# A change to a kernel

A Trainium2 kernel in Tile. Each change is traced through the code before it is run; then its result is given, and at the end why.

## The inputs

From the reference program:

~~~python
D_MODEL = 1024
BATCH = 1
SEQ = 4096
DEPTH = 1
MIX_WIDTH = D_MODEL
CONV_WIDTH = MIX_WIDTH // 2
ATTN_HEADS = 8
HEAD_DIM = (MIX_WIDTH - CONV_WIDTH) // ATTN_HEADS
ATTN_WIDTH = ATTN_HEADS * HEAD_DIM
CONV_K = 3
DILATED_CONFIGS = ((128, 1), (512, 4), (2048, 16))
Q_BLOCK = 128
NUM_BUCKETS = 32
MAX_DISTANCE = 1024
EPS = 1e-6
NEG = -1e30
kernel_name = "hybrid_shortconv_dilated_attn_block"
_drawn_inputs = setup_inputs
def setup_inputs(seed: int = 0) -> dict:
    key = jax.random.key(seed)
    ks = jax.random.split(key, 9)
    proj_cols = 4 * CONV_WIDTH + 4 * ATTN_WIDTH
    x = jax.random.normal(ks[0], (BATCH, SEQ, D_MODEL), jnp.float32)
    norm_w = 1.0 + 0.05 * jax.random.normal(ks[1], (D_MODEL,), jnp.float32)
    w_in = jax.random.normal(ks[2], (D_MODEL, proj_cols), jnp.float32) * D_MODEL ** -0.5
    conv_w = jax.random.normal(ks[3], (CONV_K, CONV_WIDTH), jnp.float32) * CONV_K ** -0.5
    conv_b = 0.01 * jax.random.normal(ks[4], (CONV_WIDTH,), jnp.float32)
    q_norm_w = 1.0 + 0.05 * jax.random.normal(ks[5], (HEAD_DIM,), jnp.float32)
    k_norm_w = 1.0 + 0.05 * jax.random.normal(ks[6], (HEAD_DIM,), jnp.float32)
    rel_bias = 0.5 * jax.random.normal(ks[7], (NUM_BUCKETS, ATTN_HEADS), jnp.float32)
    w_out = jax.random.normal(ks[8], (MIX_WIDTH, D_MODEL), jnp.float32) * MIX_WIDTH ** -0.5
    return {"x": x, "norm_w": norm_w, "w_in": w_in, "conv_w": conv_w, "conv_b": conv_b,
            "q_norm_w": q_norm_w, "k_norm_w": k_norm_w, "rel_bias": rel_bias, "w_out": w_out}
def setup_inputs(seed=0):
    import zlib
    import numpy as np
    out = dict(_drawn_inputs(seed))
    spreads = {}
    factors = {'conv_b': 8.0, 'q_norm_w': 8.0, 'k_norm_w': 8.0, 'rel_bias': 3.227}
    for name, (base, spread) in spreads.items():
        noise = np.random.default_rng([zlib.crc32(name.encode()), seed]).standard_normal(out[name].shape)
        drawn = base * np.exp(spread * noise) if base else spread * noise
        out[name] = __import__('jax').numpy.asarray(drawn.astype(out[name].dtype))
    for name, factor in factors.items():
        out[name] = (out[name] * factor).astype(out[name].dtype)
    return out
~~~

## The kernel

This version passes the check below.

~~~python
import math
from contextlib import ExitStack
import concourse.bass as bass
import concourse.tile as tile
from concourse import mybir
from concourse._compat import with_exitstack
import concourse._compat as _compat
def _warn_once_fixed(msg, *args, **kwargs):
    kwargs.pop("level", None)
_compat.warn_once_per_call_stack = _warn_once_fixed
_compat.log.warn_once_per_call_stack = _warn_once_fixed
F32 = mybir.dt.float32
F32R = mybir.dt.float32r
F16 = mybir.dt.float16
I32 = mybir.dt.int32
AF = mybir.ActivationFunctionType
OP = mybir.AluOpType
AX = mybir.AxisListType
PSUM = bass.MemoryType.PSUM
DRAM = bass.MemoryType.DRAM
S = 4096
D = 1024
WC = 4 * D
H = 8
DH = 64
KT = D // 128
NT = S // 128
DILS = (1, 4, 16)
HALF = 64
NBK = 32
EPS = 1e-6
RW = 2 * (DH + 2)
P_SCALE = 16384.0
V_SCALE = 1024.0
QK_SCALE = 1024.0
BIG = 3.0e38
VEC = 383
AHEAD = 8
F1 = 17
JOIN0 = (2, 3)
WO = (10, 1)
def dap(t, off, dims):
    return bass.AP(tensor=t.tensor, offset=t.offset + off, ap=[list(d) for d in dims])
@with_exitstack
def tile_hybrid_block(
    ctx: ExitStack,
    tc: tile.TileContext,
    x: bass.AP,
    norm_w: bass.AP,
    w_in: bass.AP,
    conv_w: bass.AP,
    conv_b: bass.AP,
    q_norm_w: bass.AP,
    k_norm_w: bass.AP,
    rel_bias: bass.AP,
    w_out: bass.AP,
    onehot: bass.AP,
    out: bass.AP,
):
    nc = tc.nc
    ctx.enter_context(tc.manual_schedule())
    xf = x.rearrange("b s d -> (b s) d")
    of = out.rearrange("b s d -> (b s) d")
    dram = ctx.enter_context(tc.tile_pool(name="dram", bufs=1, space=DRAM))
    hT_d = [dram.tile([128, KT, 256], F32, name=f"hT{c}") for c in range(16)]
    q_d = dram.tile([S, H, 128], F16, name="q_d")
    k_d = dram.tile([S, H, 192], F16, name="k_d")
    v_d = dram.tile([S, H, 128], F16, name="v_d")
    sz_d = dram.tile([S, 512], F32, name="sz_d")
    y_d = dram.tile([4, 128, S], F32, name="y_d")
    o_d0 = [dram.tile([S // 4, 4, RW], F32, name=f"o_d0_{i}") for i in range(4)]
    o_d = [None] + [dram.tile([S, 4, RW], F32, name=f"o_d{g}") for g in (1, 2)]
    def o_rows(g, t):
        rows = o_d[g][t * 128:(t + 1) * 128] if g else o_d0[t // 8][t % 8 * 128:(t % 8 + 1) * 128]
        return rows.rearrange("p a e -> p (a e)")
    vec_d = dram.tile([H, 3, VEC], F32, name="vec_d")
    bv_d = dram.tile([H, 3, 128, VEC], F32, name="bv_d")
    consts = ctx.enter_context(tc.tile_pool(name="consts", bufs=1))
    wpool = ctx.enter_context(tc.tile_pool(name="wpool", bufs=1))
    stage = [None]
    def bank(n, shape, dt=F32):
        return ps.tile(shape, dt, name=f"bank{n % 8}")
    identf = consts.tile([128, 128], F32, name="identf")
    ident16 = consts.tile([128, 128], F16, name="ident16")
    alpha = consts.tile([128, 1], F32, name="alpha")
    cvec = consts.tile([128, DH], F32, name="cvec")
    cw = consts.tile([128, 4, 4], F32, name="cw")
    wh = [wpool.tile([128, 512], F32R, name=f"wh{i}") for i in range(16)]
    wl = [wpool.tile([128, 512], F32R, name=f"wl{i}") for i in range(16)]
    hbh, hbl = [None, None], [None, None]
    def h_tiles(i):
        hbh[i] = wpool.tile([128, KT, 256], F32R, name=f"hbh{i}")
        hbl[i] = wpool.tile([128, KT, 256], F32R, name=f"hbl{i}")
    h_tiles(0)
    def split(hi, lo, src, hi_eng, lo_eng):
        if len(hi.shape) == 3 and len(src.shape) == 2:
            src = src.rearrange("p (a b) -> p a b", a=hi.shape[1])
        if hi_eng is nc.scalar:
            nc.scalar.activation(hi, src, AF.Copy)
        else:
            hi_eng.tensor_copy(hi, src)
        lo_eng.tensor_tensor(lo, src, hi.bitcast(F32), op=OP.subtract)
    def stage_in(src):
        st = stage[0].tile([128, 512], F32, name="wst")
        nc.sync.dma_start(st if len(src.ap) == 2 else st.rearrange("p (a b) -> p a b", a=src.ap[1][1]), src)
        return st
    def w_tasks(pieces, ahead=3):
        got = {}
        def dma(n):
            got[n] = stage_in(pieces[n][2])
        def spl(n):
            hi, lo, _, he, le = pieces[n]
            split(hi, lo, got.pop(n), he, le)
        tasks = [lambda n=n: dma(n) for n in range(ahead)]
        for n in range(len(pieces)):
            tasks.append(lambda n=n: spl(n))
            if n + ahead < len(pieces):
                tasks.append(lambda n=n: dma(n + ahead))
        return tasks
    def spaced(tasks, first, gap):
        out = tasks[:4] + [lambda: None] * first
        for n, task in enumerate(tasks[4:]):
            out.append(task)
            if n % 2 or n > 7:
                out += [lambda: None] * gap
        return out
    def run_tasks(tasks, n=None):
        for _ in range(len(tasks) if n is None else min(n, len(tasks))):
            tasks.pop(0)()
    def conv_w_pieces(sweep, g):
        pieces = []
        for kt in range(KT):
            src = dap(w_in, kt * 128 * WC + (2 * sweep + g) * 128, [[WC, 128], [512, 4], [1, 128]])
            pieces.append((wh[g * 8 + kt], wl[g * 8 + kt], src,
                           *((nc.scalar, nc.gpsimd if kt % 2 else nc.vector) if sweep == 0 else (nc.scalar if kt % 2 else nc.vector, nc.gpsimd))))
        return pieces
    def w_out_pieces(g):
        pieces = []
        for i in range(8 * g, 8 * g + 8):
            kt, j = i // 2, i % 2
            src = w_out[kt * 128:(kt + 1) * 128, j * 512:(j + 1) * 512]
            pieces.append((wh[i], wl[i], src, nc.scalar, nc.gpsimd if i % 2 else nc.vector))
        return pieces
    phA = ExitStack()
    stage[0] = phA.enter_context(tc.tile_pool(name="stageA", bufs=4))
    pa = phA.enter_context(tc.tile_pool(name="pa", bufs=1))
    ps = ctx.enter_context(tc.tile_pool(name="ps", bufs=1, space=PSUM))
    wh2 = [pa.tile([128, 512], F32R, name=f"wh2_{i}") for i in range(16)]
    wl2 = [pa.tile([128, 512], F32R, name=f"wl2_{i}") for i in range(16)]
    vinv = pa.tile([128, 512], F32, name="vinv")
    mhalf = pa.tile([128, H], F32, name="mhalf")
    nc.vector.memset(mhalf, -0.5)
    XT = {}
    def load_x(t):
        XT[t] = pa.tile([128, D], F32, name="xt", bufs=2)
        nc.sync.dma_start(XT[t], xf[t * 128:(t + 1) * 128, :])
    load_x(0)
    nwc = pa.tile([128, KT], F32, name="nwc")
    nc.sync.dma_start(nwc, dap(norm_w, 0, [[1, 128], [128, KT]]))
    load_x(1)
    jp = pa.tile([128, 128], I32, name="wk", bufs=3)
    nc.gpsimd.iota(jp, pattern=[[1, 128]], base=0, channel_multiplier=-1)
    nc.vector.tensor_scalar(identf, jp, 0.0, None, op0=OP.is_equal)
    nc.vector.tensor_copy(ident16, identf)
    ones = pa.tile([128, 128], F32R, name="ones")
    nc.vector.tensor_scalar(ones, jp, 0.0, 1.0, op0=OP.mult, op1=OP.add)
    def w_in_piece(cg, kt):
        return w_in[kt * 128:(kt + 1) * 128, cg * 512:(cg + 1) * 512]
    def rsqrt1(ss, n, scale, tag):
        ms = pa.tile([128, n], F32, name="rs_m" + tag, bufs=4)
        r0 = pa.tile([128, n], F32, name="rs_r" + tag, bufs=4)
        nc.vector.tensor_scalar(ms, ss, scale, EPS, op0=OP.mult, op1=OP.add)
        nc.gpsimd.tensor_tensor(r0, ms, mhalf[:, :n], op=OP.pow)
        return ms, r0
    def rsqrt2(rs, mul):
        ms, r0 = rs
        tt = pa.tile(ms.shape, F32, name=f"rs_t{ms.shape[1]}", bufs=2)
        nc.vector.tensor_tensor(tt, r0, r0, op=OP.mult)
        nc.vector.tensor_tensor(tt, tt, ms, op=OP.mult)
        nc.vector.tensor_scalar(tt, tt, -0.5 * mul, 1.5 * mul, op0=OP.mult, op1=OP.add)
        nc.vector.tensor_tensor(r0, r0, tt, op=OP.mult)
        return r0
    HT = {}
    RX = {}
    def stats1(t):
        sq = pa.tile([128, D], F16, name="xsq")
        ss = pa.tile([128, 1], F32, name="ssx", bufs=2)
        nc.scalar.activation(sq, XT[t], AF.Square, accum_out=ss)
        RX[t] = rsqrt1(ss, 1, 1.0 / D, "x")
    def stats2(t):
        nc.vector.tensor_scalar(XT[t], XT[t], rsqrt2(RX.pop(t), 1.0), None, op0=OP.mult)
    def x_transpose(t, b0=4, eng=nc.gpsimd):
        half = slice((t % 2) * 128, (t % 2) * 128 + 128)
        hi, lo = hbh[(t // 2) % 2][:, :, half], hbl[(t // 2) % 2][:, :, half]
        hs = []
        for g in range(2):
            p = bank(b0 + g, [128, 4, 128])
            h32 = pa.tile([128, 4, 128], F32, name="h32", bufs=3)
            for k in range(4):
                kt = 4 * g + k
                nc.tensor.transpose(p[:, k, :], XT[t][:, kt * 128:(kt + 1) * 128], identf)
            s = slice(4 * g, 4 * g + 4)
            nc.vector.tensor_tensor(h32, p, nwc[:, s, None].to_broadcast([128, 4, 128]), op=OP.mult)
            hs.append((h32, s))
        for h32, s in hs:
            nc.scalar.activation(hi[:, s], h32, AF.Copy)
            eng.tensor_tensor(lo[:, s], h32, hi[:, s].bitcast(F32), op=OP.subtract)
            nc.sync.dma_start(hT_d[t // 2][:, s, half], h32)
        HT[t] = (hi, lo)
    def mm(ts, j, hi_w, lo_w, between=None, run=1):
        out = [bank(j + n, [128, 512]) for n in range(len(ts))]
        for k0 in range(0, KT, run):
            for n, (p, t) in enumerate(zip(out, ts)):
                hi, lo = HT[t]
                for kt in range(k0, k0 + run):
                    nc.tensor.matmul(p, hi[:, kt, :], hi_w[kt], start=kt == 0, stop=False)
                    nc.tensor.matmul(p, hi[:, kt, :], lo_w[kt], start=False, stop=False)
                    nc.tensor.matmul(p, lo[:, kt, :], hi_w[kt], start=False, stop=kt == KT - 1)
                    if n == len(ts) - 1:
                        for task in (between or {}).get(kt, ()):
                            task()
        return out
    Q16 = {}
    PQ = {}
    def post_qk1(t, which, p):
        sq = pa.tile([128, 512], F32, name="wk", bufs=3)
        nc.scalar.activation(sq, p, AF.Square)
        ss = pa.tile([128, H], F32, name="ssq", bufs=2)
        nc.vector.tensor_reduce(ss, sq.rearrange("p (h d) -> p h d", h=H), axis=AX.X, op=OP.add)
        PQ[t, which] = (p, rsqrt1(ss, H, 1.0 / DH, "q"))
    def post_qk2(t, which, buf=None):
        p, rs = PQ.pop((t, which))
        r = rsqrt2(rs, 1.0 if which == "q" else QK_SCALE)
        qn = pa.tile([128, H, DH], F32, name="wk", bufs=3)
        nc.vector.tensor_tensor(qn, p.rearrange("p (h d) -> p h d", h=H),
                                r[:, :, None].to_broadcast([128, H, DH]), op=OP.mult)
        if which == "q":
            nc.vector.tensor_tensor(qn, qn, cvec[:, None, :].to_broadcast([128, H, DH]), op=OP.mult)
        w = 128 if which == "q" else 192
        q16 = pa.tile([128, H, w], F16, name="h16" + (buf or which), bufs=1 if which == "q" else 2)
        nc.scalar.activation(q16[:, :, 0:DH], qn, AF.Copy)
        nc.vector.tensor_tensor(q16[:, :, DH:128], qn, q16[:, :, 0:DH], op=OP.subtract)
        if which == "k":
            nc.gpsimd.tensor_copy(q16[:, :, 128:192], q16[:, :, 0:DH])
        Q16[t, which] = q16
    def qk_store(t, which):
        nc.sync.dma_start((q_d if which == "q" else k_d)[t * 128:(t + 1) * 128], Q16.pop((t, which)))
    def post_v(t, p):
        v16 = pa.tile([128, H, 128], F16, name="h16v")
        v32 = pa.tile([128, 512], F32, name="wk", bufs=3)
        nc.vector.tensor_tensor(v32, p, vs, op=OP.mult)
        pv = v32.rearrange("p (h d) -> p h d", h=H)
        nc.scalar.activation(v16[:, :, 0:DH], pv, AF.Copy)
        nc.vector.tensor_tensor(v16[:, :, DH:128], pv, v16[:, :, 0:DH], op=OP.subtract)
        nc.sync.dma_start(v_d[t * 128:(t + 1) * 128], v16)
    def post_z(t, p):
        sz = pa.tile([128, 512], F32, name="wk", bufs=3)
        nc.scalar.activation(sz, p, AF.Tanh, scale=0.5)
        nc.vector.scalar_tensor_tensor(sz, sz, 1.0, p, op0=OP.add, op1=OP.mult)
        nc.gpsimd.tensor_tensor(sz, sz, vinv, op=OP.mult)
        nc.sync.dma_start(sz_d[t * 128:(t + 1) * 128], sz)
    vs = pa.tile([128, 512], F32, name="vs")
    def w_steps():
        W = ((4, wh[0:8], wl[0:8]), (5, wh[8:16], wl[8:16]), (6, wh2[0:8], wl2[0:8]), (7, wh2[8:16], wl2[8:16]))
        pieces = [(cg, kt, hi[kt], lo[kt]) for cg, hi, lo in W for kt in range(KT)]
        got = {}
        spare = [wpool.tile([128, 2048], F32, name=n) for n in ("hbh1", "hbl1")]
        def dma(n):
            if n >= len(pieces):
                return
            i = n % 12
            if i < 4:
                got[n] = stage_in(w_in_piece(*pieces[n][:2]))
            else:
                got[n] = spare[i // 4 - 1][:, (i % 4) * 512:(i % 4 + 1) * 512]
                nc.sync.dma_start(got[n], w_in_piece(*pieces[n][:2]))
        for n in range(AHEAD):
            dma(n)
        def step(n):
            cg, kt, hi, lo = pieces[n]
            raw = got.pop(n)
            if cg == 6:
                nc.scalar.activation(wh2[8 + kt], raw, AF.Abs, scale=nwc[:, kt:kt + 1])
            split(hi, lo, raw, nc.scalar, LO[n])
            dma(n + AHEAD)
        LO = [nc.gpsimd if n in (0, 1) or n > 8 and n % 3 == 2 else nc.vector for n in range(len(pieces))]
        return [lambda n=n: step(n) for n in range(len(pieces))]
    def v_sums():
        pcs = bank(7, [128, 512])
        for n in range(KT):
            nc.tensor.matmul(pcs, ones, wh2[8 + n], start=n == 0, stop=n == KT - 1)
        nc.vector.tensor_scalar(vinv, pcs, 1e-30, None, op0=OP.max)
    def v_scales():
        nc.vector.reciprocal(vs, vinv)
        nc.vector.tensor_scalar(vs, vs, V_SCALE, None, op0=OP.mult)
        nc.vector.tensor_scalar(vinv, vinv, 0.5 / (V_SCALE * P_SCALE), None, op0=OP.mult)
    rb = pa.tile([NBK + 1, H], F32, name="rb")
    ria = pa.tile([128, 1], F32, name="ria")
    OH = {}
    def bias_load(g):
        if g == 0:
            nc.vector.memset(rb, 1.0)
            nc.sync.dma_start(rb[0:NBK, :], rel_bias)
        OH[g] = pa.tile([128, 512], F32, name="wk", bufs=3)
        nc.sync.dma_start(OH[g][0:NBK + 1, 0:VEC], onehot[:, g, :])
    def bias_rows(g):
        if g == 0:
            nc.vector.reciprocal(ria, alpha)
        oh = OH.pop(g)
        bv = pa.tile([128, 512], F32, name="wk", bufs=3)
        p = bank(4, [128, 512])
        nc.tensor.matmul(p[0:H, 0:VEC], rb, oh[0:NBK + 1, 0:VEC], start=True, stop=True)
        nc.vector.tensor_scalar(bv[0:H, 0:VEC], p[0:H, 0:VEC], ria[0:H, :], BIG, op0=OP.mult, op1=OP.min)
        nc.sync.dma_start(vec_d[:, g, :], bv[0:H, 0:VEC])
    def bias_copies(g):
        nc.sync.dma_start(dap(bv_d, g * 128 * VEC, [[3 * 128 * VEC, H], [VEC, 128], [1, VEC]]),
                          dap(vec_d, g * VEC, [[3 * VEC, H], [0, 128], [1, VEC]]))
    def first_chunk_pieces():
        pieces = []
        for g in range(4):
            s = slice(2 * g, 2 * g + 2)
            pieces.append((hbh[0][:, s], hbl[0][:, s], hT_d[0][:, s], nc.scalar, nc.vector))
        return pieces
    def taps():
        for j in range(3):
            nc.sync.dma_start(cw[:, :, j], dap(conv_w, j * 512, [[1, 128], [128, 4]]))
        nc.sync.dma_start(cw[:, :, 3], dap(conv_b, 0, [[1, 128], [128, 4]]))
    def gains():
        nc.vector.scalar_tensor_tensor(cq[:, 2, :], cq[:, 0, :], -0.125, cq[:, 1, :], op0=OP.mult, op1=OP.mult)
        cab = pa.tile([128, DH], F32, name="cab")
        nc.vector.scalar_tensor_tensor(cab, cq[:, 2, :], -1.0, cq[:, 2, :], op0=OP.mult, op1=OP.max)
        cm = pa.tile([128, 2], F32, name="cm")
        nc.vector.tensor_reduce(cm[:, 0:1], cab, axis=AX.X, op=OP.max)
        nc.vector.tensor_scalar(cm[:, 0:1], cm[:, 0:1], 1e-30, None, op0=OP.max)
        nc.vector.tensor_scalar(alpha, cm[:, 0:1], 1.0 / (QK_SCALE * QK_SCALE), None, op0=OP.mult)
        nc.vector.reciprocal(cm[:, 1:2], cm[:, 0:1])
        nc.vector.tensor_scalar(cvec, cq[:, 2, :], cm[:, 1:2], QK_SCALE, op0=OP.mult, op1=OP.mult)
    WQ, WK, WV, WZ = (wh[0:8], wl[0:8]), (wh[8:16], wl[8:16]), (wh2[0:8], wl2[0:8]), (wh2[8:16], wl2[8:16])
    tw = w_steps()
    cq = pa.tile([128, 3, DH], F32, name="cq")
    nc.sync.dma_start(cq[:, 0, :], dap(q_norm_w, 0, [[0, 128], [1, DH]]))
    nc.sync.dma_start(cq[:, 1, :], dap(k_norm_w, 0, [[0, 128], [1, DH]]))
    step = lambda: run_tasks(tw, 1)
    stats1(0)
    stats1(1)
    stats2(0)
    stats2(1)
    run_tasks(tw, 2)
    x_transpose(0, 4, nc.vector)
    run_tasks(tw, 2)
    x_transpose(1, 6)
    run_tasks(tw, 4)
    pq = mm((0, 1), 0, *WQ, {kt: [step] for kt in range(KT)}, 4)
    between = {kt: [step] for kt in range(KT)}
    between[0].append(lambda: post_qk1(0, "q", pq[0]))
    between[1].append(lambda: post_qk1(1, "q", pq[1]))
    between[2].append(gains)
    between[3].append(lambda: post_qk2(0, "q"))
    between[5].append(lambda: post_qk2(1, "q", "v"))
    pk = mm((0, 1), 2, *WK, between)
    load_x(2)
    load_x(3)
    between = {kt: [step] for kt in range(KT)}
    between[0] += [lambda: post_qk1(0, "k", pk[0]), lambda: qk_store(0, "q")]
    between[1].append(lambda: post_qk1(1, "k", pk[1]))
    between[2].append(lambda: qk_store(1, "q"))
    between[3].append(lambda: post_qk2(0, "k"))
    between[5].append(lambda: post_qk2(1, "k"))
    between[0].remove(step)
    between[1].remove(step)
    between[2][0] = v_sums
    for kt in (4, 5, 6):
        between[kt].append(step)
    pv = mm((0, 1), 0, *WV, between)
    between = {kt: [] for kt in range(KT)}
    between[0].append(lambda: qk_store(0, "k"))
    between[1].append(lambda: stats1(2))
    between[2].append(lambda: stats2(2))
    between[3] += [lambda: h_tiles(1), lambda: x_transpose(2), v_scales]
    between[4] += [lambda: qk_store(1, "k"), lambda: stats1(3)]
    between[5].append(lambda: post_v(0, pv[0]))
    between[6].append(lambda: stats2(3))
    between[7].append(lambda: post_v(1, pv[1]))
    pz = mm((0, 1), 2, *WZ, between)
    pq = mm((2,), 0, *WQ)[0]
    post_z(0, pz[0])
    post_z(1, pz[1])
    for t in range(2, NT - 2):
        post_qk1(t, "q", pq)
        x_transpose(t + 1)
        load_x(t + 2)
        post_qk2(t, "q")
        pk = mm((t,), 1, *WK)[0]
        if 6 <= t < 9:
            bias_load(t - 6)
        post_qk1(t, "k", pk)
        stats1(t + 2)
        pv = mm((t,), 2, *WV)[0]
        qk_store(t, "q")
        post_qk2(t, "k")
        stats2(t + 2)
        post_v(t, pv)
        pz = mm((t,), 3, *WZ)[0]
        post_z(t, pz)
        if t + 1 < NT - 2:
            pq = mm((t + 1,), 0, *WQ)[0]
        else:
            break
        qk_store(t, "k")
        if 6 <= t < 9:
            bias_rows(t - 6)
        if 9 <= t < 12:
            bias_copies(t - 9)
        if t == 12:
            taps()
        if t == 13:
            nc.vector.tensor_scalar(cw, cw, 0.5, None, op0=OP.mult)
    a, b = NT - 2, NT - 1
    tw = w_tasks(first_chunk_pieces() + conv_w_pieces(0, 0) + conv_w_pieces(0, 1), 4)
    run_tasks(tw, 4)
    x_transpose(b)
    nxt = lambda: run_tasks(tw, 2)
    between = {n: [nxt] for n in range(8)}
    between[0] = [lambda: qk_store(a - 1, "k")]
    pq = mm((a, b), 0, *WQ, between)
    between = {n: [nxt] for n in range(8)}
    between[0] = [lambda: post_qk1(a, "q", pq[0]), lambda: post_qk1(b, "q", pq[1])]
    between[2].append(lambda: post_qk2(a, "q"))
    between[4].append(lambda: post_qk2(b, "q", "v"))
    pk = mm((a, b), 2, *WK, between)
    between = {n: [nxt] for n in range(8)}
    between[0] = [lambda: post_qk1(a, "k", pk[0]), lambda: post_qk1(b, "k", pk[1]), lambda: qk_store(a, "q")]
    between[2].append(lambda: qk_store(b, "q"))
    between[2].append(lambda: post_qk2(a, "k"))
    between[4].append(lambda: post_qk2(b, "k"))
    pv = mm((a, b), 4, *WV, between)
    run_tasks(tw)
    between = {0: [lambda: post_v(a, pv[0])], 2: [lambda: qk_store(a, "k")], 3: [lambda: post_v(b, pv[1])],
               4: [lambda: qk_store(b, "k")]}
    pz = mm((a, b), 0, *WZ, between)
    post_z(a, pz[0])
    post_z(b, pz[1])
    phA.close()
    phB = ExitStack()
    stage[0] = phB.enter_context(tc.tile_pool(name="stageB", bufs=4))
    pb = phB.enter_context(tc.tile_pool(name="pb", bufs=1))
    YC, YA, PR = {}, {}, {}
    def y_src(t):
        return dap(y_d, t * 128, [[S, 128], [128 * S, 4], [1, 128]])
    def y_piece(t):
        a, b = divmod(t % 4, 2)
        at = (slice(None), slice(4 * a, 4 * a + 4), slice(128 * b, 128 * b + 128))
        YC[t] = (hbh[0][at], hbl[0][at])
        return (*YC[t], y_src(t), nc.scalar, nc.gpsimd)
    def conv_half(t, j):
        hi, lo = YC[t]
        PR[t, j] = p = bank((2 * t + j) % 6, [128, 512])
        for kt in range(4):
            w_h, w_l = wh[2 * kt + j], wl[2 * kt + j]
            nc.tensor.matmul(p, hi[:, kt, :], w_h, start=kt == 0, stop=False)
            nc.tensor.matmul(p, hi[:, kt, :], w_l, start=False, stop=False)
            yield
            nc.tensor.matmul(p, lo[:, kt, :], w_h, start=False, stop=False)
            yield
    M = {}
    def c_room1():
        m = wpool.tile([128, 2048], F32, name="hbh1")
        M["co", 0] = m[:, 0:1584]
        M["jn"] = [m[:, 1584 + 64 * i:1648 + 64 * i] for i in range(2)]
        M["sz", 0] = pb.tile([128, 512], F32, name="hb32", bufs=2)
        M["ja0", 0] = pb.tile([128, 512], F32, name="hb32", bufs=2)
    def c_room2():
        m = [pb.tile([128, 2048], F32, name=n) for n in ("qs0", "qs1", "ks0", "ks1", "kx0", "kx1")]
        M["co", 1], M["co", 2] = m[0][:, 0:1584], m[1][:, 0:1584]
        M["sz", 1], M["sz", 2], M["ja2"], M["ja0", 1] = (m[2][:, 512 * i:512 * i + 512] for i in range(4))
        M["xr", 0], M["xr", 1], M["xr", 2] = m[3][:, 0:1024], m[3][:, 1024:2048], m[4][:, 0:1024]
        M["res", 0], M["res", 1], M["ja1"] = m[4][:, 1024:2048], m[5][:, 0:1024], m[5][:, 1024:1536]
    def c_room3():
        y = wpool.tile([128, 4, 4, 128], F32R, name="hbl1")
        M["ya"] = [(y[:, 2 * i], y[:, 2 * i + 1]) for i in range(2)]
    def c_load(t):
        co, sz = M["co", t % 3], M["sz", t % 3]
        for g in range(3):
            nc.sync.dma_start(co[:, g * 528:(g + 1) * 528], o_rows(g, t))
        nc.sync.dma_start(sz, sz_d[t * 128:(t + 1) * 128])
    def xr_load(t):
        nc.sync.dma_start(M["xr", t % 3], xf[t * 128:(t + 1) * 128])
    def join(t):
        ot = M["co", t % 3].rearrange("p (g h e) -> p g h e", g=3, h=H)
        nm, dn = ot[:, :, :, DH], ot[:, :, :, DH + 1]
        jn = M["jn"][t % 2]
        mn, den = jn[:, 0:H], jn[:, H:2 * H]
        w, dd = (jn[:, (2 + 3 * i) * H:(5 + 3 * i) * H].rearrange("p (g h) -> p g h", g=3) for i in range(2))
        a = [m.rearrange("p (h e) -> p h e", h=H) for m in (M["ja0", t % 2], M["ja1"], M["ja2"])]
        nc.vector.tensor_tensor(mn, nm[:, 0], nm[:, 1], op=OP.min)
        nc.vector.tensor_tensor(mn, mn, nm[:, 2], op=OP.min)
        nc.vector.tensor_tensor(w, mn[:, None, :].to_broadcast([128, 3, H]), nm, op=OP.subtract)
        nc.scalar.activation(w, w, AF.Exp)
        yield
        nc.vector.tensor_tensor(dd, w, dn, op=OP.mult)
        nc.vector.tensor_tensor(den, dd[:, 0], dd[:, 1], op=OP.add)
        nc.vector.tensor_tensor(den, den, dd[:, 2], op=OP.add)
        nc.vector.reciprocal(mn, den)
        nc.vector.tensor_tensor(w, w, mn[:, None, :].to_broadcast([128, 3, H]), op=OP.mult)
        yield
        for g in (2, 0, 1):
            eng = nc.gpsimd if g == 2 else nc.vector
            eng.tensor_tensor(a[g], ot[:, g, :, 0:DH], w[:, g, :, None].to_broadcast([128, H, DH]), op=OP.mult)
        yield
        nc.vector.tensor_tensor(a[0], a[0], a[1], op=OP.add)
        nc.vector.tensor_tensor(a[0], a[0], a[2], op=OP.add)
        (nc.gpsimd if t > 1 else nc.vector).tensor_tensor(a[0], a[0], M["sz", t % 3].rearrange("p (h e) -> p h e", h=H), op=OP.mult)
    def y_transpose(t):
        ya = M["ja0", t % 2]
        YA[t] = p = bank(6 + t % 2, [128, 4, 128])
        for j in range(4):
            nc.tensor.transpose(p[:, j, :], ya[:, j * 128:(j + 1) * 128], identf)
    def y_split(t):
        split(*M["ya"][t % 2], YA.pop(t), nc.scalar, nc.vector)
    def attn_half(t, between=None):
        res, xr = M["res", t % 2], M["xr", t % 3]
        hi, lo = M["ya"][t % 2]
        for j in range(2):
            p = PR.pop((t, j))
            for kt in range(4):
                w_h, w_l = wh[2 * (kt + 4) + j], wl[2 * (kt + 4) + j]
                nc.tensor.matmul(p, hi[:, kt, :], w_h, start=False, stop=False)
                nc.tensor.matmul(p, hi[:, kt, :], w_l, start=False, stop=False)
                nc.tensor.matmul(p, lo[:, kt, :], w_h, start=False, stop=kt == 3)
            c = slice(j * 512, (j + 1) * 512)
            nc.vector.tensor_tensor(res[:, c], p, xr[:, c], op=OP.add)
            if between:
                next(between, None)
            if t == NT - 1:
                nc.sync.dma_start(of[t * 128:(t + 1) * 128, c], res[:, c])
        if t < NT - 1:
            nc.sync.dma_start(of[t * 128:(t + 1) * 128, :], res)
    HP = {}
    def load_h(n, g):
        if n < 32:
            h32 = pb.tile([128, 2, 256], F32, name="hb32", bufs=2)
            nc.sync.dma_start(h32, hT_d[n % 16][:, 2 * g:2 * g + 2])
            HP[n, g] = h32
    def split_h(n, g):
        if n < 32:
            s = slice(2 * g, 2 * g + 2)
            split(hbh[n % 2][:, s], hbl[n % 2][:, s], HP.pop((n, g)), nc.vector, nc.gpsimd)
    MB, GB = {}, {}
    bg = []
    todo = []
    def conv_tail(c, cg, m, gt):
        w = 257 if c == 15 else 256
        cc = ctile("cc", 257, 2)
        k = cw[:, cg, :]
        a = 1 if c == 0 else 0
        t0 = c * 256 - 1
        def f0():
            nc.vector.tensor_scalar(cc[:, :w], m[:, 0:w], k[:, 0:1], k[:, 3:4], op0=OP.mult, op1=OP.add)
        def f1():
            nc.vector.scalar_tensor_tensor(cc[:, :w], m[:, 1:1 + w], k[:, 1:2], cc[:, :w], op0=OP.mult, op1=OP.add)
        def f2():
            nc.vector.scalar_tensor_tensor(cc[:, :w], m[:, 2:2 + w], k[:, 2:3], cc[:, :w], op0=OP.mult, op1=OP.add)
            nc.gpsimd.tensor_tensor(cc[:, :w], cc[:, :w], gt[:, :w], op=OP.mult)
        def f3():
            nc.sync.dma_start(y_d[cg, :, t0 + a:t0 + w], cc[:, a:w])
        return [f0, f1, f2] + [lambda: None] * 10 + [f3]
    load_h(1, 0)
    load_h(1, 1)
    early = {}
    for name, w, bufs in (("mb0", 259, 2), ("gb0", 257, 2), ("cu", 256, 1), ("ct", 256, 1), ("cc", 257, 2)):
        early[name] = pb.tile([128, w], F32, name=name, bufs=bufs)
    def ctile(name, w, bufs=1):
        return early.pop(name) if name in early else pb.tile([128, w], F32, name=name, bufs=bufs)
    def conv_gen():
        ne = 0
        for n in range(32):
            sweep, c = divmod(n, 16)
            hi, lo = hbh[n % 2], hbl[n % 2]
            for g in range(2):
                cg = 2 * sweep + g
                m = ctile(f"mb{g}", 259, 2)
                gt = ctile(f"gb{g}", 257, 2)
                if c == 0:
                    if g == 1:
                        run_tasks(bg)
                    nc.vector.memset(m[:, 0:2], 0.0)
                    nc.vector.memset(gt[:, 0:1], 0.0)
                else:
                    nc.vector.tensor_copy(m[:, 0:2], MB[g][:, 256:258])
                    nc.vector.tensor_copy(gt[:, 0:1], GB[g][:, 256:257])
                if c == 15:
                    nc.vector.memset(m[:, 258:259], 0.0)
                MB[g], GB[g] = m, gt
                cu = ct = None
                for e, j in enumerate((0, 2, 3, 1)):
                    p = bank((2, 0, 1)[ne % 3], [128, 256])
                    ne += 1
                    for kt in range(KT):
                        wj = slice(j * 128, j * 128 + 128)
                        w_h, w_l = wh[g * 8 + kt][:, wj], wl[g * 8 + kt][:, wj]
                        nc.tensor.matmul(p, w_h, hi[:, kt, :], start=kt == 0, stop=False)
                        nc.tensor.matmul(p, w_h, lo[:, kt, :], start=False, stop=False)
                        nc.tensor.matmul(p, w_l, hi[:, kt, :], start=False, stop=kt == KT - 1)
                        if kt < KT - 1:
                            yield
                    if j == 0:
                        cu = ctile("cu", 256)
                        nc.scalar.activation(cu, p, AF.Copy)
                    elif j == 2:
                        nc.vector.tensor_tensor(m[:, 2:258], p, cu, op=OP.mult)
                    elif j == 3:
                        ct = ctile("ct", 256)
                        nc.scalar.activation(ct, p, AF.Tanh, scale=0.5)
                        nc.vector.scalar_tensor_tensor(ct, ct, 1.0, p, op0=OP.add, op1=OP.mult)
                    else:
                        nc.vector.tensor_tensor(gt[:, 1:257], p, ct, op=OP.mult)
                        todo.extend(conv_tail(c, cg, m, gt))
                    if g == 0:
                        split_h(n + 1, e)
                        load_h(n + 1 + (e + 2) // 4, (e + 2) % 4)
                    yield
                if c == 15:
                    run_tasks(bg)
                    if n < 31 or g == 0:
                        pieces = conv_w_pieces(1, g) if sweep == 0 else w_out_pieces(g)
                        bg.extend(spaced(w_tasks(pieces, 4), 6, 1))
                if n == 30 and g == 1:
                    bg.extend(spaced(w_tasks([y_piece(t) for t in range(4)], 4), 6, 1))
        c_room1()
        c_load(0)
        m = wpool.tile([128, 2048], F32, name="hbl1")
        pieces = w_out_pieces(1)
        raw = [m[:, i * 512:(i + 1) * 512] for i in range(4)]
        for n, piece in enumerate(pieces):
            if n < 4:
                nc.sync.dma_start(raw[n], piece[2])
            else:
                raw.append(stage_in(piece[2]))
        bg.extend([lambda: None] * WO[0])
        for st, (hi, lo, _, he, le) in zip(raw, pieces):
            bg.append(lambda hi=hi, lo=lo, st=st, he=he, le=le: split(hi, lo, st, he, le))
            bg.extend([lambda: None] * WO[1])
        for t, j in ((0, 0), (0, 1), (1, 0)):
            yield from conv_half(t, j)
    dense = conv_gen()
    state = dict(done=False, owed=0.0)
    def fill(n):
        state["owed"] += n
        while state["owed"] >= 1.0 and not state["done"]:
            state["owed"] -= 1.0
            if bg:
                bg.pop(0)()
            if todo:
                todo.pop(0)()
            try:
                next(dense)
            except StopIteration:
                state["done"] = True
    qs = [pb.tile([128, S], F16, name=f"qs{i}") for i in range(2)]
    ks = [pb.tile([128, S], F16, name=f"ks{i}") for i in range(2)]
    kx = [pb.tile([128, S], F16, name=f"kx{i}") for i in range(2)]
    bt = pb.tile([128, 4, 2, 256], F32, name="bt")
    def b_slot(pr, g):
        return 3 if pr == 3 and g == 1 else g
    def load_bias(pr, g):
        for i in range(2):
            nc.sync.dma_start(bt[:, b_slot(pr, g), i, :], dap(bv_d, ((2 * pr + i) * 3 + g) * 128 * VEC + 127, [[VEC - 1, 128], [1, 256]]))
    def load_stacks(pr, a, b):
        for i in range(2):
            h = 2 * pr + i
            for dst, src in ((qs, q_d[a:b, h, :]), (ks, k_d[a:b, h, 0:128]), (kx, k_d[a:b, h, 64:192])):
                nc.sync.dma_start(dst[i][:, a:b], src, transpose=True)
    VR = H * 128
    def v_rows(pr, tok, dims):
        return dap(v_d, tok * VR + pr * 256, dims)
    def load_v(pr, g, grp):
        d = DILS[g]
        vt = pb.tile([128, 12, 256], F16, name="vt", bufs=2)
        if d == 16:
            r = grp * 4
            nc.sync.dma_start(vt[0:64, 0:4, :], v_rows(pr, r, [[16 * VR, 64], [VR, 4], [1, 256]]))
            nc.sync.dma_start(vt[:, 4:8, :], v_rows(pr, 16 * 64 + r, [[16 * VR, 128], [VR, 4], [1, 256]]))
            nc.sync.dma_start(vt[64:128, 8:12, :], v_rows(pr, 16 * 192 + r, [[16 * VR, 64], [VR, 4], [1, 256]]))
        elif d == 4:
            r = grp
            nc.sync.dma_start(vt[0:64, 0, :], v_rows(pr, r, [[4 * VR, 64], [1, 256]]))
            nc.sync.dma_start(vt[:, 1:8, :], v_rows(pr, 4 * 64 + r, [[4 * VR, 128], [512 * VR, 7], [1, 256]]))
            nc.sync.dma_start(vt[64:128, 8, :], v_rows(pr, 4 * 960 + r, [[4 * VR, 64], [1, 256]]))
        else:
            lo = 1 if grp == 0 else 0
            hi = 8 if grp == 3 else 9
            nc.sync.dma_start(vt[:, lo:hi, :], v_rows(pr, 128 * (8 * grp + lo) - 64, [[VR, 128], [128 * VR, hi - lo], [1, 256]]))
            if grp == 0:
                nc.sync.dma_start(vt[0:64, 0, :], v_rows(pr, 0, [[VR, 64], [1, 256]]))
            if grp == 3:
                nc.sync.dma_start(vt[64:128, 8, :], v_rows(pr, S - 64, [[VR, 64], [1, 256]]))
        return vt
    groups = [(pr, g, grp) for pr in range(4) for g in ((0, 2, 1) if pr < 3 else (1, 2, 0))
              for grp in range(4)]
    units = []
    for gi, (pr, g, grp) in enumerate(groups):
        d = DILS[g]
        for b in range(8):
            if d == 16:
                r, n, nb = grp * 4 + b // 2, b % 2, 2
                vidx = (b // 2 + 4 * n, b // 2 + 4 * n + 4)
            elif d == 4:
                r, n, nb, vidx = grp, b, 8, (b, b + 1)
            else:
                r, n, nb, vidx = 0, 8 * grp + b, 32, (b, b + 1)
            lead, last = n == 0, n == nb - 1
            units.append(dict(pr=pr, g=g, d=d, grp=grp, gi=gi, b=b, r=r, q0=128 * n,
                              k0=128 * n - (0 if lead else 64), kn=256 - 64 * lead - 64 * last,
                              b0=64 if lead else 0, vidx=vidx,
                              cut=(0, 64 if lead or last else 128),
                              rows=[(0, 64 if lead else 128), (64, 64) if last else (0, 128)]))
    VT, OT, ST = {}, {}, {}
    def cols(d, r, a, n):
        return slice(r + d * a, r + d * (a + n - 1) + 1, d)
    def qk(u):
        U = units[u]
        if U["b"] == 0:
            OT[U["gi"]] = pb.tile([128, 8, 2, DH + 2], F32, name="ot", bufs=2)
        p = bank(3 if u % 2 else 6, [128, 2, 256])
        qc, kc = cols(U["d"], U["r"], U["q0"], 128), cols(U["d"], U["r"], U["k0"], U["kn"])
        for i in range(2):
            nc.tensor.matmul(p[:, i, 0:U["kn"]], qs[i][:, qc], ks[i][:, kc], start=True, stop=False)
            nc.tensor.matmul(p[:, i, 0:U["kn"]], qs[i][:, qc], kx[i][:, kc], start=False, stop=True)
        ST[u] = p
    def logits(u):
        U = units[u]
        ot, kn, p = OT[U["gi"]], U["kn"], ST[u]
        L = pb.tile([128, 2, 256], F32, name="L", bufs=3)
        for i in range(2):
            nc.vector.tensor_tensor_reduce(
                out=L[:, i, 0:kn], in0=p[:, i, 0:kn], in1=bt[:, b_slot(U["pr"], U["g"]), i, U["b0"]:U["b0"] + kn],
                scale=alpha, scalar=BIG, op0=OP.add, op1=OP.min, accum_out=ot[:, U["b"], i, DH:DH + 1])
        ST[u] = L
    def exps(u):
        U = units[u]
        ot, kn, b, L = OT[U["gi"]], U["kn"], U["b"], ST[u]
        for i in range(2):
            nc.scalar.activation(L[:, i, 0:kn], L[:, i, 0:kn], AF.Exp, scale=-1.0,
                                 bias=ot[:, b, i, DH:DH + 1], accum_out=ot[:, b, i, DH + 1:DH + 2])
    def tr(u):
        L = ST[u]
        p = bank(4 if u % 2 else 7, [128, 2, 2, 128])
        for j, c0 in enumerate(units[u]["cut"]):
            for i in range(2):
                nc.tensor.transpose(p[:, j, i, :], L[:, i, c0:c0 + 128], identf)
        ST[u] = p
    def p_hi(u):
        hi = pb.tile([128, 2, 2, 128], F16, name="ph", bufs=2)
        nc.scalar.activation(hi, ST[u], AF.Copy, scale=P_SCALE)
        ST[u] = (ST[u], hi)
    def p_lo(u):
        p, hi = ST[u]
        lo = pb.tile([128, 2, 2, 128], F16, name="pl", bufs=2)
        nc.vector.scalar_tensor_tensor(lo, p, P_SCALE, hi, op0=OP.mult, op1=OP.subtract)
        ST[u] = (hi, lo)
    def av(u):
        U = units[u]
        hi, lo = ST.pop(u)
        vt = VT[U["gi"]]
        p = bank(5, [128, 2, 2 * DH])
        for i in range(2):
            seq = []
            for j, (r0, rows) in enumerate(U["rows"]):
                v = vt[r0:r0 + rows, U["vidx"][j], i * 128:i * 128 + 128]
                seq.append((lo[r0:r0 + rows, j, i, :], v[:, 0:DH], p[:, i, 0:DH]))
                seq.append((hi[r0:r0 + rows, j, i, :], v, p[:, i, :]))
            seq = [seq[1], seq[0], seq[2], seq[3]]
            for n, (a, v, o) in enumerate(seq):
                nc.tensor.matmul(o, a, v, start=n == 0, stop=n == len(seq) - 1)
        nc.scalar.activation(OT[U["gi"]][:, U["b"], :, 0:DH], p[:, :, DH:2 * DH], AF.Copy)
        ST[u] = p
    def o_sum(u):
        U = units[u]
        ot = OT[U["gi"]]
        o = ot[:, U["b"], :, 0:DH]
        nc.vector.tensor_tensor(o, o, ST.pop(u)[:, :, 0:DH], op=OP.add)
    def o_store(gi):
        U = units[8 * gi]
        ot = OT.pop(gi)
        g, grp, d = U["g"], U["grp"], U["d"]
        base, R = U["pr"] * RW, 4 * RW
        src = ot.rearrange("p b i e -> p b (i e)")
        if d == 16:
            for n in range(2):
                dst = dap(o_d[g], (2048 * n + 4 * grp) * R + base, [[16 * R, 128], [R, 4], [1, RW]])
                nc.sync.dma_start(dst, src[:, n:8:2, :])
        elif d == 4:
            nc.sync.dma_start(dap(o_d[g], grp * R + base, [[4 * R, 128], [512 * R, 8], [1, RW]]), src)
        else:
            nc.sync.dma_start(dap(o_d0[grp], base, [[R, 128], [128 * R, 8], [1, RW]]), src)
    NU = len(units)
    start, tail = 48, 0
    per = (2048 + 24 - start) / (NU - tail)
    fill(F1)
    load_stacks(0, 0, 512)
    load_bias(0, 0)
    VT[0] = load_v(*groups[0])
    fill(start - F1)
    for u in range(2):
        qk(u)
        logits(u)
    exps(0)
    first = None
    for u in range(NU):
        U = units[u]
        if U["b"] == 0 and U["gi"] + 1 < len(groups):
            VT[U["gi"] + 1] = load_v(*groups[U["gi"] + 1])
        tr(u)
        p_hi(u)
        if u + 1 < NU:
            exps(u + 1)
        fill(per / 2)
        p_lo(u)
        if u > 0:
            av(u - 1)
        if u + 2 < NU:
            qk(u + 2)
        if u + 3 == NU:
            c_room2()
            c_load(1)
            xr_load(0)
        if u > 0:
            o_sum(u - 1)
        if u + 2 < NU:
            logits(u + 2)
        if u > 8 and U["b"] == 1:
            o_store(U["gi"] - 1)
        fill(per / 2)
        if state["done"]:
            for _ in range(4):
                if bg:
                    bg.pop(0)()
        if u >= NU - JOIN0[0]:
            first = first or join(0)
            for _ in range(JOIN0[1]):
                next(first, None)
        pr = U["pr"]
        if pr == 0 and U["g"] == 0 and U["grp"] == 0:
            if U["b"] < 4:
                load_stacks(0, max(512, 1024 * U["b"]), 1024 * U["b"] + 1024)
            if U["b"] == 4:
                load_bias(0, 2)
                load_bias(0, 1)
                load_bias(3, 1)
        if pr < 3 and U["g"] == 1:
            if U["grp"] == 3 and U["b"] in (1, 3, 5):
                a = {1: 0, 3: 1024, 5: 2048}[U["b"]]
                load_stacks(pr + 1, a, a + 1024)
                if U["b"] == 5:
                    load_stacks(pr + 1, 3072, S)
                    if pr < 2:
                        load_bias(pr + 1, 1)
            if U["grp"] == 0 and U["b"] == 0:
                load_bias(pr + 1, 0)
                load_bias(pr + 1, 2)
    while not state["done"]:
        fill(1)
    list(conv_half(1, 1))
    av(NU - 1)
    list(first)
    o_sum(NU - 1)
    o_store(U["gi"])
    run_tasks(todo)
    run_tasks(bg)
    list(conv_half(2, 0))
    y_transpose(0)
    c_room3()
    y_split(0)
    list(conv_half(2, 1))
    c_load(2)
    xr_load(1)
    second = join(1)
    next(second)
    next(second)
    for t in range(NT):
        piece = None
        if t + 3 < NT:
            c_load(t + 3)
        if t + 2 < NT:
            xr_load(t + 2)
        if t + 4 < NT:
            piece = y_piece(t + 4)
            raw = stage_in(piece[2])
        attn_half(t, second if t == 0 else None)
        if t + 3 < NT:
            list(conv_half(t + 3, 0))
        if t + 1 < NT:
            y_transpose(t + 1)
            y_split(t + 1)
        if t + 3 < NT:
            list(conv_half(t + 3, 1))
        if piece:
            split(piece[0], piece[1], raw, piece[3], piece[4])
        if t + 2 < NT:
            list(join(t + 2))
    phB.close()
def _onehot():
    import numpy as np
    a = np.zeros((NBK + 1, 3, VEC), np.float32)
    hb, me = NBK // 2, NBK // 4
    for g, d in enumerate(DILS):
        for u in range(VEC):
            j = u - 191
            if abs(j) > HALF:
                a[NBK, g, u] = 1e30
                continue
            n = abs(j * d)
            big = me + int(math.log(max(n, 1) / me) / math.log(1024 / me) * (hb - me)) if n >= me else n
            a[(hb if j > 0 else 0) + min(big, hb - 1), g, u] = -1.0
    return a
_INS = ['x', 'norm_w', 'w_in', 'conv_w', 'conv_b', 'q_norm_w', 'k_norm_w', 'rel_bias', 'w_out']
_OUTS = [((1, 4096, 1024), 'float32')]
def kernel(**inputs):
    import numpy as _np
    import concourse.bacc as _bacc
    import concourse.tile as _tile
    from concourse import mybir as _mybir
    from concourse.bass_utils import run_bass_kernel_spmd as _run
    nc = _bacc.Bacc("TRN2", target_bir_lowering=False, num_devices=1)
    arrays, args = {}, []
    named = [(n, _np.ascontiguousarray(inputs[n])) for n in _INS] + [("onehot", _onehot())]
    for name, a in named:
        arrays[f"in_{name}_dram"] = a
        args.append(nc.dram_tensor(f"in_{name}_dram", a.shape, _mybir.dt.from_np(a.dtype), kind="ExternalInput").ap())
    for i, (shape, dtype) in enumerate(_OUTS):
        dt = _mybir.dt.from_np(_np.dtype(dtype))
        args.append(nc.dram_tensor(f"out_{i}_dram", shape, dt, kind="ExternalOutput").ap())
    with _tile.TileContext(nc) as tc:
        tile_hybrid_block(tc, *args)
    r = _run(nc, [arrays], core_ids=[0])
    got = tuple(r.results[0][f"out_{i}_dram"] for i in range(len(_OUTS)))
    return got[0]
~~~

## The check

Each version is built for the chip and then run in the instruction-level simulator with its race detector on. The run must end, and the outputs must be finite and agree with the reference within bounds. A version can fail by a data race, a semaphore race, a deadlock, NaN or inf, wrong values, a read of memory that it has not written, or a refusal by the build. The simulator fills memory that was never written with NaN and refuses most reads of bytes that still belong to an earlier tile. Tile gives a tile its slot at its first write; tiles of one tag take their slots in the order in which the code first writes them, while other ready work may be reordered; a deadlock over slots is found when the kernel is built.

## Change 1, to the kernel above

~~~diff
--- before.py
+++ after.py
@@ -665,11 +665,10 @@
     def load_bias(pr, g):
         for i in range(2):
             nc.sync.dma_start(bt[:, b_slot(pr, g), i, :], dap(bv_d, ((2 * pr + i) * 3 + g) * 128 * VEC + 127, [[VEC - 1, 128], [1, 256]]))
-    def load_stacks(pr, a, b):
-        for i in range(2):
-            h = 2 * pr + i
-            for dst, src in ((qs, q_d[a:b, h, :]), (ks, k_d[a:b, h, 0:128]), (kx, k_d[a:b, h, 64:192])):
-                nc.sync.dma_start(dst[i][:, a:b], src, transpose=True)
+    def load_stacks(pr, i, a, b):
+        h = 2 * pr + i
+        for dst, src in ((qs, q_d[a:b, h, :]), (ks, k_d[a:b, h, 0:128]), (kx, k_d[a:b, h, 64:192])):
+            nc.sync.dma_start(dst[i][:, a:b], src, transpose=True)
     VR = H * 128
     def v_rows(pr, tok, dims):
         return dap(v_d, tok * VR + pr * 256, dims)
@@ -797,7 +796,8 @@
     start, tail = 48, 0
     per = (2048 + 24 - start) / (NU - tail)
     fill(F1)
-    load_stacks(0, 0, 512)
+    for i in range(2):
+        load_stacks(0, i, 0, 512)
     load_bias(0, 0)
     VT[0] = load_v(*groups[0])
     fill(start - F1)
@@ -841,20 +841,23 @@
                 next(first, None)
         pr = U["pr"]
         if pr == 0 and U["g"] == 0 and U["grp"] == 0:
-            if U["b"] < 4:
-                load_stacks(0, max(512, 1024 * U["b"]), 1024 * U["b"] + 1024)
-            if U["b"] == 4:
+            if U["b"] == 0:
+                load_stacks(0, 0, 512, 1024)
+                load_stacks(0, 1, 512, 1024)
+            elif U["b"] < 3:
+                load_stacks(0, U["b"] - 1, 1024, 2048)
+            elif U["b"] == 4:
                 load_bias(0, 2)
                 load_bias(0, 1)
                 load_bias(3, 1)
+        if pr == 0 and U["g"] == 0 and U["grp"] == 1 and U["b"] < 4:
+            load_stacks(0, U["b"] % 2, 2048 + 1024 * (U["b"] // 2), 3072 + 1024 * (U["b"] // 2))
         if pr < 3 and U["g"] == 1:
-            if U["grp"] == 3 and U["b"] in (1, 3, 5):
-                a = {1: 0, 3: 1024, 5: 2048}[U["b"]]
-                load_stacks(pr + 1, a, a + 1024)
-                if U["b"] == 5:
-                    load_stacks(pr + 1, 3072, S)
-                    if pr < 2:
-                        load_bias(pr + 1, 1)
+            if U["grp"] == 3:
+                c = 1024 * (U["b"] // 2)
+                load_stacks(pr + 1, U["b"] % 2, c, c + 1024)
+                if U["b"] == 5 and pr < 2:
+                    load_bias(pr + 1, 1)
             if U["grp"] == 0 and U["b"] == 0:
                 load_bias(pr + 1, 0)
                 load_bias(pr + 1, 2)
~~~

### Trace

1. The diff in order.
   - `load_stacks(pr, i, a, b)` now takes the head index `i` and issues three transposing DMAs into `qs[i]`, `ks[i]` and `kx[i]` instead of six for both heads.
   - The prologue calls it for i = 0 and 1 over columns 0..512.
   - Pair 0, g = 0, grp 0: b = 0 loads 512..1024 for both heads. b = 1 and 2 load 1024..2048 for heads 0 and 1. b = 3 loads nothing, and b = 4 loads the biases.
   - Pair 0, g = 0, grp 1: b = 0..3 load 2048..4096 in four pieces.
   - g = 1, grp 3, pr < 3: every b loads one head's 1024 columns of the next pair. `load_bias(pr + 1, 1)` stays at b = 5.
   - No tag, pool, PSUM bank or tile shape changes.

2. Names and shapes. `h = 2 * pr + i` picks the same head as before, and `dst[i][:, a:b]` takes a source of `b - a` rows by 128 columns. The widths are 512 or 1024, the two that the old calls used. All three DMAs remain on `nc.sync`, in F16, with `transpose=True` into SBUF. Does the new outer `for i in range(2)` disturb a closure? `load_bias`, `qk`, `exps`, `tr` and `av` each bind their own `i`; the lambdas in `conv_gen` take default arguments and `h_tiles` has a parameter. Nothing reads an outer `i`.

3. Do the new pieces cover pair 0? Head 0 gets 0..512, 512..1024 (u = 0), 1024..2048 (u = 1), 2048..3072 (u = 8, b = 0: 0 % 2 = 0, 2048 + 0), 3072..4096 (u = 10, b = 2). Head 1 gets 0..512, 512..1024 (u = 0), 1024..2048 (u = 2), 2048..3072 (u = 9), 3072..4096 (u = 11). Both heads are complete and each piece comes once.

4. Is some column read before it is loaded? With d = 1, unit n reads queries 128n..128n+128 and keys up to 128n+192. The order within an iteration is `qk(u + 2)` first and the loads last.
   - `qk(0)`, `qk(1)`: keys to 320, inside the prologue's 512. `qk(2)` in u = 0: to 448, also inside.
   - `qk(3)` in u = 1: to 576. The piece 512..1024 was issued at the end of u = 0.
   - `qk(6)` in u = 4: to 960. `qk(7)` in u = 5: to 1088, with head 0's piece from u = 1 and head 1's from u = 2.
   - `qk(14)` in u = 12: to 1984. `qk(15)` in u = 13: to 2112, with the pieces of u = 8 and u = 9 issued.
   - `qk(23)` in u = 21: to 3136, with the pieces of u = 10 and u = 11 issued.
   - `qk(31)`: keys start at 3904, kn = 192, and end at 4096.
   The d = 16 units begin with `qk(32)` in u = 30, when all 4096 columns are in. Every read follows its write in the code, so Tile sees a true dependency on the DMA.

5. Does a prefetch for pair pr + 1 overwrite columns that the current pair still has to read? The units there have d = 4, r = 3. Unit b reads queries from 512b + 3 and keys from 512b - 256 + 3 for b > 0. At the end of iteration b, `qk` has been issued through b + 2.
   - b = 0, head 0, 0..1024: the next unit is b = 3, with keys from 1283 and queries from 1539. Clear.
   - b = 1, head 1, 0..1024: the next unit is 4, with keys from 1795. Clear.
   - b = 2, head 0, 1024..2048: the next unit is 5, with keys from 2307. Clear.
   - b = 3, head 1, same columns: the next unit is 6, with keys from 2819. Clear.
   - b = 4, head 0, 2048..3072: the next unit is 7, with keys from 3331 and queries from 3587. Clear, by 259 columns.
   - b = 5, head 1, 2048..3072: all eight units are issued.
   - b = 6 and 7, 3072..4096: all issued as well.
   `units[u]["r"]` is 3 for grp 3 only, and the earlier groups are fully issued. Readers already issued, such as unit 2 with keys 771..1791 against the write of 0..1024, stand before the write in the code, so Tile adds the wait on the TensorE reads.

6. The new prefetch ends later: head 0's last piece now comes at b = 6 and head 1's at b = 7, where the old code finished at b = 5. Iteration 6 issues `qk` of the next pair's first unit, and iteration 7 its second. Do these need columns not yet in?
   - Next pair 1 or 2 starts with g = 0: keys to 192 and 320, loaded at b = 0 and b = 1. Its third unit needs 448.
   - Next pair 3 starts with g = 1, grp 0, d = 4, r = 0. Unit 0 needs keys 0..765, loaded at b = 0 and 1. Unit 1, issued in iteration 7, has k0 = 64, kn = 256 and reads tokens 256..1277, so it needs 1024..2048, loaded at b = 2 and 3. Unit 2 reads to 1789.
   - Unit 3, issued in the next group's iteration 1, reads to 2301, loaded at b = 4 and 5. Unit 5 is the first to pass 3072 (k0 = 576, up to 3325) and is issued in iteration 3, after both last pieces.
   The read in iteration 6 and the write after it touch disjoint columns, and each head keeps its own tile.

7. Bias slots. `load_bias(pr + 1, 1)` at b = 5 writes slot 1 after `logits(u + 2)` has been issued for b = 7, the last g = 1 reader. The guard `pr < 2` still spares pair 3, whose g = 1 bias lives in slot 3 from u = 4. `load_bias(pr + 1, 0)` and `(…, 2)` at grp 0, b = 0 are untouched. The `elif U["b"] == 4` branch is reached at u = 4, since 4 fails both `== 0` and `< 3`.

8. Transposes in flight together. The Trainium skill's DMA page says that two transposing streams on different queues corrupt each other, while those issued from SP are one stream. All of these come from `nc.sync`, so no second stream appears.

9. Can a later sync-queue wait close a cycle? Under `manual_schedule` each added transpose waits only on TensorE reads or earlier DMAs that come before it in the code. For example, b = 0's piece waits on `qk` of unit 2 and older, which wait in turn on earlier logits and DMAs. No pool slot is requested by the new calls. All edges that the new calls add point backward, so likely no cycle forms.

10. End of the kernel. `c_room2` reuses names `qs0` to `kx1` at u + 3 == NU, in pair 3. The last `load_stacks` is in pair 2, and pair 3's `qk` calls are already issued there, since `qk(u + 2)` of the last unit precedes the call. Unaffected.

11. Weighing. The riskiest new accesses are head 0's write of 2048..3072 at b = 4 with unit 7 unread, and the last pieces landing at b = 6 and 7. The first is closed by `k0=128 * n - (0 if lead else 64)`, giving tokens from 3331. The second is closed by the next pair's reads, which stay below 1280 until both pieces are issued. No step leaves a fault, so the forecast is that the check passes.

Verdict before the run: it passes the check (chance of passing: 96 in 100).

### Result

The version passed the check.

## Why change 1 passed

A near version read memory that it had not written, or went out of bounds:

~~~text
RuntimeError: Attempt to read data for sbuf tensor ks1_6417 (id: 940) accessed memory that's potentially conflicting with
  - wl2_2_160 (line 149, id: 63)
~~~

From that version to this one:

~~~diff
--- before.py
+++ after.py
@@ -842,8 +842,9 @@
         pr = U["pr"]
         if pr == 0 and U["g"] == 0 and U["grp"] == 0:
-            if U["b"] < 2:
-                load_stacks(0, U["b"], 512, 1024)
-            elif U["b"] < 4:
-                load_stacks(0, U["b"] - 2, 1024, 2048)
+            if U["b"] == 0:
+                load_stacks(0, 0, 512, 1024)
+                load_stacks(0, 1, 512, 1024)
+            elif U["b"] < 3:
+                load_stacks(0, U["b"] - 1, 1024, 2048)
             elif U["b"] == 4:
                 load_bias(0, 2)
~~~

The narrowest place is the first d = 1 group of pair 0. The prologue loads columns 0..512 for both heads. Iteration u issues `qk(u + 2)` before the loads at its end. In u = 1, `qk(3)` has k0 = 320 and kn = 256, so its keys end at 576 in both `ks[0]` and `ks[1]`. Both heads therefore need 512..1024 by the end of u = 0. `load_stacks(0, 0, 512, 1024)` and `load_stacks(0, 1, 512, 1024)` under `if U["b"] == 0:` supply it.

The near version used `load_stacks(0, U["b"], 512, 1024)` for b < 2. Head 1's piece was then issued at the end of u = 1, after `qk(3)`. Columns 512..575 of `ks1` were unwritten at that read and their bytes still belonged to `wl2_2`, a tile of the closed phase A pool. The message names exactly that read of `ks1`; that the reader is `qk(3)` is recounted from the code, since the message gives no reader.

The rule comes from the code order and the message: a dependency exists only on a write that precedes the read.

Later pieces lead their readers: 1024..2048 is in by u = 2, before `qk(7)` in u = 5. Overwrites for the next pair trail the readers. The least distance to an unissued unit is 259 columns, at b = 0, 2 and 4; at b = 4, 2048..3072 is written while unit 7 reads from 3331.

The trace in hindsight. The forecast was right. Step 4 decided it: it placed `qk(3)` in u = 1 with keys to 576 and the 512..1024 pieces at the end of u = 0, the margin the near version lost for head 1. The pass agrees with the overwrite bounds of step 5, the late pieces of step 6 and the absence of a slot cycle in step 9. Step 11 named later accesses as the riskiest, and the near run shows the 512 boundary of step 4 was the closer one. The transpose stream question of step 8 rests on the Trainium skill's DMA page, and the run settles nothing about it on a chip.

To carry over. When a prefetch is split by head and spread over iterations, find for every head the first unit whose key window crosses each piece's start, and check that the piece is issued before that unit's read, counting how many units ahead the reads are issued.
